# A change to a kernel

A Trainium2 kernel in raw Bass. Each change is traced through the code before it is run; then its result is given, and at the end why.

## The inputs

From the reference program:

~~~python
D_MODEL = 2048
BATCH = 1
SEQ = 256
DEPTH = 1
MEM_LEN = 256
MLA_HEADS = 8
MLA_NOPE_DIM = 128
MLA_ROPE_DIM = 64
MLA_QK_DIM = MLA_NOPE_DIM + MLA_ROPE_DIM
MLA_V_DIM = 128
MLA_Q_RANK = 512
MLA_KV_RANK = 256
SB_HEADS = 8
SB_HEAD_DIM = 128
MLA_OUT = MLA_HEADS * MLA_V_DIM
SB_OUT = SB_HEADS * SB_HEAD_DIM
D_MIX = MLA_OUT + SB_OUT
IN_SPLITS = (MLA_Q_RANK,
             MLA_Q_RANK + MLA_KV_RANK,
             MLA_Q_RANK + MLA_KV_RANK + MLA_ROPE_DIM,
             MLA_Q_RANK + MLA_KV_RANK + MLA_ROPE_DIM + SB_OUT,
             MLA_Q_RANK + MLA_KV_RANK + MLA_ROPE_DIM + 2 * SB_OUT)
IN_COLS = MLA_Q_RANK + MLA_KV_RANK + MLA_ROPE_DIM + 3 * SB_OUT
MEM_HEADS = 4
MEM_HEAD_DIM = 128
N_GROUPS = 4
EXPERTS_PER_GROUP = 8
N_EXPERTS = N_GROUPS * EXPERTS_PER_GROUP
TOP_K = 2
D_EXPERT = 512
Q_BLOCK = 128
ROPE_THETA = 10000.0
EPS = 1e-6
kernel_name = "hymba_mla_stickbreaking_hiermoe_block"
~~~

The reference program's inputs, by name, type and shape:

~~~text
x: float32 [1, 256, 2048]
mem: float32 [1, 256, 2048]
positions: int32 [1, 256]
norm_mix: float32 [1, 2048]
w_in: float32 [1, 2048, 3904]
norm_q_lat: float32 [1, 512]
w_q_b: float32 [1, 512, 1536]
norm_kv_lat: float32 [1, 256]
w_kv_b: float32 [1, 256, 2048]
norm_mla_out: float32 [1, 1024]
norm_sb_out: float32 [1, 1024]
w_out: float32 [1, 2048, 2048]
norm_mem_x: float32 [1, 2048]
norm_mem_src: float32 [1, 2048]
w_mem_q: float32 [1, 2048, 512]
w_mem_kv: float32 [1, 2048, 1024]
w_mem_o: float32 [1, 512, 2048]
norm_ffn: float32 [1, 2048]
w_group: float32 [1, 2048, 4]
b_group: float32 [1, 4]
w_expert_router: float32 [1, 2048, 32]
b_expert: float32 [1, 32]
w_gate: float32 [1, 32, 2048, 512]
w_up: float32 [1, 32, 2048, 512]
w_down: float32 [1, 32, 512, 2048]
norm_final: float32 [2048]
~~~

## The kernel

This version passes the check below. Parts that the changes do not touch are left out, as marked.

~~~python
from contextlib import ExitStack
import concourse.bass as bass
from concourse import mybir
F32 = mybir.dt.float32
F32R = mybir.dt.float32r
I32 = mybir.dt.int32
U32 = mybir.dt.uint32
ALU = mybir.AluOpType
ACT = mybir.ActivationFunctionType
AX = mybir.AxisListType.X
P = 128
SEQ, D = 256, 2048
TT = SEQ // P
KD = D // P
# ... lines 15 to 19 left out
FE = 512
SLOTS = 32
NJ = P // SLOTS
MAX_PASSES = SEQ // SLOTS
FIRST_PIECES = [(0, 2), (2, 4), (4, 8)]
AHEAD = 3
# ... lines 26 to 30 left out
RING = 4
# ... lines 32 to 38 left out
Q_LAT, KV_LAT, SB_Q, SB_K, SB_V, Q_PE, Q_NOPE, K_NOPE, V_MLA = 0, 1, 2, 4, 6, 8, 9, 11, 13
MEM_K, MEM_V, W_OUT, MEM_Q, MEM_O, CHUNKS = 15, 16, 17, 25, 26, 30
def chunk_tiles(c):
# ... lines 42 to 47 left out
    return MEM_HEADS if c >= MEM_O else KD
# ... lines 49 to 51 left out
for _c in range(CHUNKS):
    if _c == W_OUT:
        UNITS += [(_c + g, i) for i0, i1 in ((0, 3), (3, 4)) for g in range(2) for i in range(i0, i1)]
    elif _c != W_OUT + 1:
        UNITS += [(_c, i) for i in range(chunk_tiles(_c) // UK)]
POS = {unit: n for n, unit in enumerate(UNITS)}
# ... lines 58 to 61 left out
MEM_UNITS = [(c, i) for c in (MEM_K, MEM_V) for i in range(KD // UK)]
# ... lines 63 to 66 left out
SPLITS = [("mix", KD), ("q", 4), ("kv", 2), ("mem", KD), ("out", KD), ("memx", KD)]
# ... lines 68 to 72 left out
SPLIT_K = dict(SPLITS)
# ... lines 74 to 80 left out
def layer(nc, x, mem, positions, norm_mix, w_in, norm_q_lat, w_q_b, norm_kv_lat, w_kv_b,
          norm_mla_out, norm_sb_out, w_out, norm_mem_x, norm_mem_src, w_mem_q, w_mem_kv,
          w_mem_o, norm_ffn, w_group, b_group, w_expert_router, b_expert, w_gate, w_up,
          w_down, norm_final, out):
    ctx = ExitStack()
    sems = {}
    def S(name):
        if name not in sems:
            sems[name] = ctx.enter_context(nc.semaphore(name))
        return sems[name]
    with ctx:
        base = nc.sbuf_base + (-nc.sbuf_base) % 64
        at = [base]
        limit = nc.sbuf_usable_end
        def place(name, shape, dt=F32, offset=None):
            size = 4
            for s in shape[1:]:
                size *= s
            if offset is None:
                offset = at[0]
                at[0] += size + (-size) % 64
            assert offset + size <= limit, (name, offset + size, limit)
            return nc.alloc_sbuf_tensor_at(name, shape, dt, offset=offset)
        x_res = place("x_res", [P, TT, D])
        a_hi_at = at[0]
        a_hi = place("a_hi", [P, KD, SEQ], F32R)
        a_lo_at = at[0]
        a_lo = place("a_lo", [P, KD, SEQ], F32R)
        w_at = at[0]
        w_raw = place("w_raw", [P, RING, UK, UN])
        w_hi = place("w_hi", [P, RING, UK, UN], F32R)
        w_lo = place("w_lo", [P, RING, UK, UN], F32R)
        nat = place("nat", [P, 2, TT, UN])
        km_at = at[0]
        km_t = place("km_t", [P, MEM_HEADS, SEQ])
        v_mem = place("v_mem", [P, TT, UN])
        ident = place("ident", [P, P])
        ones = place("ones", [P, P])
        above_at = at[0]
        above = place("above", [P, P])
        sb_mask_at = at[0]
        sb_mask = place("sb_mask", [P, BLK])
        mla_mask_at = at[0]
        mla_mask = place("mla_mask", [P, BLK])
        before = sb_mask[:, 0:P]
        g_nat_at = at[0]
        g_nat = place("g_nat", [86, P])
        g_t = place("g_t", [P, 86])
        g_ffn = place("g_ffn", [P, KD])
        sums = place("sums", [P, 16])
        rstd = place("rstd", [P, 16])
        rope_cs = place("rope_cs", [P, 2, TT, ROPE // 2])
        small = place("small", [P, 64])
        hot_0 = place("hot_0", [P, TT, SLOTS])
        minus_half = place("minus_half", [P, TT])
        iota32 = place("iota32", [P, SLOTS])
        gate_w = place("gate_w", [P, 2, TT])
        rel = place("rel", [P, 2, TT])
        chunk_ss = place("chunk_ss", [P, TT, 4])
        head_ss = place("head_ss", [P, TT, 2, HEADS])
        head_junk = place("head_junk", [P, HD])
        n_iter = place("n_iter", [P, 4], I32)
        pos_i = place("pos_i", [P, TT], I32)
        e_at = at[0]
        qsb_t = place("qsb_t", [P, HEADS, SEQ])
        ksb_t = place("ksb_t", [P, HEADS, SEQ])
        v_sb = place("v_sb", [P, TT, HEADS * HD])
        q_t = place("q_t", [P, HEADS, SEQ])
        qpe_t = place("qpe_t", [P, HEADS // 2, SEQ])
        k_at = at[0]
        k_t = place("k_t", [P, HEADS, SEQ])
        kpe_t = place("kpe_t", [P, SEQ])
        v_mla = place("v_mla", [P, TT, HEADS * HD])
        o_at = at[0]
        o_cat = place("o_cat", [P, TT, D])
        c_q = place("c_q", [P, TT, Q_RANK])
        c_kv = place("c_kv", [P, TT, KV_RANK + ROPE])
        mem_junk = place("mem_junk", [P, D], offset=km_at)
        mem_sb = place("mem_sb", [P, TT, D], offset=o_at)
        cq_hi = place("cq_hi", [P, 4, SEQ], F32R, offset=k_at)
# ... lines 161 to 167 stand in the diff
        a2_hi = place("a2_hi", [P, KD, SEQ], F32R, offset=e_at)
        a2_lo = place("a2_lo", [P, KD, SEQ], F32R, offset=e_at + 16 * 1024)
        at[0] -= (Q_RANK + KV_RANK + ROPE) * TT * 4
        p_mla = place("p_mla", [P, 2, BLK])
        pt_mla = place("pt_mla", [P, BLK])
        sb_e = place("sb_e", [P, BLK])
        sb_l = place("sb_l", [P, BLK])
        sb_b = place("sb_b", [P, 2, BLK])
        sb_m = place("sb_m", [P, BLK])
        row_m = place("row_m", [P, HEADS, TT])
        row_n = place("row_n", [P, HEADS, TT])
        row_s = place("row_s", [P, HEADS, TT])
        row_r = place("row_r", [P, HEADS, TT])
        pm = place("pm", [P, 2, 2, SEQ], offset=a_hi_at + 12 * 1024)
        pmt = place("pmt", [P, 2, 2, 2, P], offset=a_hi_at + 4096)
        mrow = place("mrow", [P, 4, MEM_HEADS, TT], offset=a_hi_at + 8192)
        o_mem = place("o_mem", [P, TT, UN], offset=w_at + 48 * 1024)
        memo_lo = place("memo_lo", [P, MEM_HEADS, SEQ], F32R, offset=w_at + 52 * 1024)
        h_t = place("h_t", [P, 2, 4, SEQ], offset=a_hi_at + 4096)
        end_at = e_at + 80 * 1024
        junk1 = place("junk1", [P, UN], offset=end_at + 6144)
        junk2 = place("junk2", [P, UN], offset=a_hi_at + 12 * 1024)
        w_r = place("w_r", [P, KD, 36], offset=end_at)
        b_r = place("b_r", [P, 36], offset=end_at + 2304)
        rt = place("rt", [P, 800], offset=end_at + 2496)
        top_i = place("top_i", [P, 2, TT, 8], U32, offset=end_at + 5696)
        xe = place("xe", [P, KD, SLOTS], offset=end_at)
        x_slots = place("x_slots", [P, UN], offset=end_at + 2048)
        x_slots_0 = place("x_slots_0", [P, UN], offset=sb_mask_at)
        y_sb = place("y_sb", [P, UN], offset=end_at + 4096)
        comb_0 = place("comb_0", [P, TT, SLOTS], offset=g_nat_at)
        hot = place("hot", [P, TT, SLOTS], offset=g_nat_at + 256)
        hot_f = place("hot_f", [P, 2, TT, SLOTS], offset=above_at)
        turned_6 = place("turned_6", [P, TT + 1, P], offset=mla_mask_at)
        comb = place("comb", [P, TT, NJ, SLOTS], offset=end_at + 6144)
        sg = place("sg", [P, P], offset=end_at + 6144 + 1024)
        act = place("act", [P, P], offset=end_at + 6144 + 1536)
        g_fin = place("g_fin", [P, D], offset=e_at)
        squares = place("squares", [P, UN], offset=w_at)
        squares_v = place("squares_v", [P, UN], offset=w_at + 2048)
        x_gain = place("x_gain", [P, BY_GAIN, UN], offset=w_at + 4096)
        comb_t, act_t = turned_6[:, 0:TT, :], turned_6[:, TT, :]
        h_nat = place("h_nat", [P, TT, KD, P], offset=a_hi_at)
        ps = [ctx.enter_context(nc.psum_tensor(f"ps{i}", [P, 512], F32)) for i in range(8)]
        def unit_src(c, i):
            rows = slice(i * UK * P, (i + 1) * UK * P)
            def cols(w, n0, n=UN):
                return w[0, rows, n0:n0 + n].rearrange("(k p) n -> p k n", p=P)
            def headed(w, width, h0, nh, lo, hi):
                return w[0, rows, h0 * width:(h0 + nh) * width].rearrange(
                    "(k p) (h c) -> p k h c", p=P, c=width)[:, :, :, lo:hi]
            if MEM_K <= c <= MEM_V:
                return [cols(w_mem_kv, (c - MEM_K) * UN)]
            if c < Q_PE:
                n0 = {Q_LAT: 0, KV_LAT: Q_RANK}.get(c, Q_RANK + KV_RANK + ROPE + (c - SB_Q) * UN)
                return [cols(w_in, n0, chunk_cols(c))]
            if c == Q_PE:
                return [headed(w_q_b, HD + ROPE, 0, HEADS, HD, HD + ROPE)]
            if c < K_NOPE:
                return [headed(w_q_b, HD + ROPE, 4 * (c - Q_NOPE), 4, 0, HD)]
            if c < V_MLA:
                return [headed(w_kv_b, 2 * HD, 4 * (c - K_NOPE), 4, 0, HD)]
            if c < W_OUT:
                return [headed(w_kv_b, 2 * HD, 4 * (c - V_MLA), 4, HD, 2 * HD)]
            if c < MEM_Q:
                q, g = divmod(c - W_OUT, 2)
                rows = slice((g * HEADS + i * UK) * P, (g * HEADS + (i + 1) * UK) * P)
                return [w_out[0, rows, q * UN:(q + 1) * UN].rearrange("(k p) n -> p k n", p=P)]
            if c == MEM_Q:
                return [cols(w_mem_q, 0)]
            return [cols(w_mem_o, (c - MEM_O) * UN)]
        def chunk_out(c):
            if c in BY_VECTOR:
                return S("chunk_added"), BY_VECTOR.index(c) + 1
            return S("chunk_copied"), sum(1 for d in range(c + 1) if d not in BY_VECTOR)
        def turned_dst(c):
            if c == MEM_K:
                return km_t[:, :, :]
            if c in (SB_Q, SB_Q + 1):
                return qsb_t[:, 4 * (c - SB_Q):4 * (c - SB_Q) + 4, :]
            if c in (SB_K, SB_K + 1):
                return ksb_t[:, 4 * (c - SB_K):4 * (c - SB_K) + 4, :]
            if c in (Q_NOPE, Q_NOPE + 1):
                return q_t[:, 4 * (c - Q_NOPE):4 * (c - Q_NOPE) + 4, :]
            if c == Q_PE:
                return qpe_t[:, :, :]
            if c in (K_NOPE, K_NOPE + 1):
                return k_t[:, 4 * (c - K_NOPE):4 * (c - K_NOPE) + 4, :]
            return qsb_t[:, 0:4, :]
        qm_t = qsb_t
        bank0 = {}
        n = 0
        for c in TURNED:
            bank0[c] = n
            n += 1 if c == KV_LAT else 2
        def turn_bank(m):
            return 4 + m % (2 if bank0[KV_LAT] <= m < bank0[MEM_K] else 4)
        def turn_free(m):
            if m < bank0[KV_LAT]:
                return m - 3
            return m - 1 if m < bank0[MEM_K] else bank0[MEM_K]
        def acc_bank(c):
            if c in (MEM_K, MEM_V):
                return 2
            return 2 * ((c - W_OUT) % 2) if c >= W_OUT else 2 * (c % 2)
        def bank_user(c):
            return {MEM_K: V_MLA, MEM_V: MEM_K, W_OUT: V_MLA + 1, W_OUT + 1: MEM_V}.get(c, c - 2)
        SS_MEM, SS_X, SS_Q, SS_KV, SS_A, SS_B, SS_X1, SS_X2, = range(0, 16, 2)
        block = ctx.enter_context(nc.Block())
        @block.sync
        def _(sp):
            def load_small():
                for gain, r0, rows in ((norm_mem_src, 16, 16), (norm_mem_x, 32, 16),
                                       (norm_q_lat, 48, 4), (norm_kv_lat, 52, 2), (norm_mla_out, 54, 8),
                                       (norm_sb_out, 62, 8), (norm_ffn, 70, 16)):
                    sp.dma_start(g_nat[r0:r0 + rows, :], gain[0].rearrange("(k p) -> k p", p=P)
                                 ).then_inc(S("gains_loaded"), 16)
                for t in range(TT):
                    sp.dma_start(pos_i[:, t:t + 1], positions[0, t * P:(t + 1) * P].rearrange(
                        "(p a) -> p a", a=1)).then_inc(S("pos_loaded"), 16)
                sp.dma_start(g_ffn[:, :], norm_ffn[0].rearrange("(p k) -> p k", k=KD)).then_inc(
                    S("ffn_gain_loaded"), 16)
            def early_piece(n):
                if n == 0:
                    sp.wait_ge(S("split_turned"), SPLIT0["memx"] // 2)
                    sp.wait_ge(S("head_squared"), 4 * HEADS)
                if n < 8:
# ... lines 295 to 301 stand in the diff
                    if j == 2 and side == 0:
                        sp.wait_ge(S("w_used"), START[MEM_Q])
                    cols = slice(side * D // 2, (side + 1) * D // 2)
                    sp.dma_start((down0, down1)[j // 2][:, j % 2, cols],
                                 w_down[0, 0, j * P:(j + 1) * P, cols]).then_inc(
                                     S(f"down_loaded{j}"), 16)
            for u, (c, i) in enumerate(UNITS):
                if u < X_PARTS:
                    cols = slice(u * D // X_PARTS, (u + 1) * D // X_PARTS)
                    sp.dma_start(x_res[:, :, cols], x[0, :, cols].rearrange("(t p) d -> p t d", p=P)
                                 ).then_inc(S(f"x_loaded{u}"), 16)
                if u == RING:
                    load_small()
                if u >= RING:
                    sp.wait_ge(S("w_split"), u - RING + 1)
                dst = w_raw[:, u % RING, :, 0:chunk_cols(c)]
                (src,) = unit_src(c, i)
                if len(src.shape) == 4:
                    for k in range(UK):
                        sp.dma_start(dst[:, k, :].rearrange("p (h c) -> p h c", h=src.shape[2]),
                                     src[:, k]).then_inc(S(f"w_loaded{u % RING}"), 16)
                else:
                    sp.dma_start(dst, src).then_inc(S(f"w_loaded{u % RING}"), 16)
                if u in EARLY_AT:
                    early_piece(EARLY_AT.index(u))
            def load_gate_up(e, side, used=None, halves=(0, 1), sides=(0, 1)):
                wg = w_gate[0, e].rearrange("(p k) f -> p (k f)", k=KD)
                wu = w_up[0, e].rearrange("(p k) f -> p (k f)", k=KD)
                half = KD // 2 * FE
                for b in halves:
                    if used is not None:
# ... lines 333 to 341 stand in the diff
                    if used is not None:
                        sp.wait_ge(S(f"down_used{b}"), used)
                    for jj in range(2):
                        sp.dma_start(dst[:, jj, :], wd[:, 2 * b + jj, :]).then_inc(
                            S(f"down_loaded{2 * b + jj}"), 16)
            sp.wait_ge(S("w_used"), START[MEM_O])
            load_gate_up(0, 0, halves=(0,), sides=(1,))
            sp.wait_ge(S("mem_scored"), 4)
            load_gate_up(0, 0, halves=(0,), sides=(0,))
            sp.wait_ge(S("w_split"), len(UNITS))
            load_gate_up(1, 1, halves=(0,), sides=(0,))
            sp.wait_ge(S("w_used"), len(UNITS))
            load_gate_up(1, 1, halves=(0,), sides=(1,))
            load_gate_up(1, 1, halves=(1,))
            for n, (k0, k1) in enumerate(FIRST_PIECES):
                if k1 < KD // 2:
                    sp.wait_ge(S("first_used"), n + 1)
# ... lines 359 to 365 stand in the diff
            load_down(1, 1)
            load_gate_up(AHEAD, AHEAD % 2, AHEAD - 1, halves=(0,))
            load_down(AHEAD - 1, AHEAD - 1)
            load_gate_up(AHEAD, AHEAD % 2, AHEAD - 1, halves=(1,))
            load_down(AHEAD, AHEAD)
# ... lines 371 to 377 stand in the diff
            with sp.If(total > EXPERTS):
# ... lines 379 to 385 stand in the diff
            sp.wait_ge(S("gu_used1"), total_1)
            sp.dma_start(g_fin[:, :], norm_final.rearrange("(a d) -> a d", a=1).to_broadcast([P, D])
                         ).then_inc(S("final_gain_loaded"), 16)
            for made, need, t, f in (("final", 2, 0, 0), ("final", NJ, 0, 1), ("final_scaled", 2, 1, 0)):
                sp.wait_ge(S(made), need)
                cols = slice(f * D // 2, (f + 1) * D // 2)
                sp.dma_start(out[0, t * P:(t + 1) * P, cols], x_res[:, t, cols]).then_inc(
                    S("stored"), 16)
            sp.wait_ge(S("final"), NJ + 1)
            sp.wait_ge(S("final_scaled"), BY_GAIN)
            cols = slice(D // 2, D)
            sp.dma_start(out[0, P:2 * P, cols], x_res[:, 1, cols]).then_inc(S("stored"), 16)
            sp.wait_ge(S("stored"), 16 * 2 * TT)
        @block.tensor
        def _(pe):
            def split_turn(name, src, k_from=0, k_to=None):
                k0, kn = SPLIT0[name], SPLIT_K[name]
                for kk in range(k_from // 2, (kn if k_to is None else k_to) // 2):
                    b = k0 // 2 + kk
                    if bank_before(b) is not None:
                        pe.wait_ge(S("split_lo"), 2 * bank_before(b) + 2)
                    if name == "mix" and kk % 2 == 0:
                        pe.wait_ge(S(f"x_loaded{kk // 2}"), 16)
                    for i in range(2):
                        for t in range(TT):
                            k = 2 * kk + i
                            mm = pe.transpose(ps[SPLIT_BANK[b]][:, i * SEQ + t * P:i * SEQ + (t + 1) * P],
                                              src[:, t, k * P:(k + 1) * P], ident[:, :])
                    mm.then_inc(S("split_turned"), 1)
            def out_turn(n):
                p, b = OUT_PAIRS[n], SPLIT0["out"] // 2 + n
                pe.wait_ge(S("o_copied"), 2 * (p % 4) + 2)
                if n < 6:
                    pe.wait_ge(S("split_lo"), 2 * bank_before(b) + 2)
                for i in range(2):
                    for t in range(TT):
                        k = 2 * p + i
                        mm = pe.transpose(ps[SPLIT_BANK[b]][:, i * SEQ + t * P:i * SEQ + (t + 1) * P],
                                          o_cat[:, t, k * P:(k + 1) * P], ident[:, :])
                mm.then_inc(S("split_turned"), 1)
            def project_units(c, units, a0=0, hi=a_hi, lo=a_lo):
                kn, n = chunk_tiles(c), chunk_cols(c)
                acc = [ps[acc_bank(c) + t] for t in range(TT)]
                for i in units:
                    if i == 0 and c >= 2:
                        pe.wait_ge(*chunk_out(bank_user(c)))
                    u = POS[(c, i)]
                    pe.wait_ge(S("w_rounded"), u + 1)
                    pe.wait_ge(S("w_split"), u + 1)
                    for j in range(UK):
                        k = i * UK + j
                        for t in range(TT):
                            xh = hi[:, a0 + k, t * P:(t + 1) * P]
                            xl = lo[:, a0 + k, t * P:(t + 1) * P]
                            wh, wl = w_hi[:, u % RING, j, 0:n], w_lo[:, u % RING, j, 0:n]
                            pe.matmul(acc[t][:, 0:n], xh, wh, start=(k == 0), stop=False)
                            pe.matmul(acc[t][:, 0:n], xh, wl, start=False, stop=False)
                            mm = pe.matmul(acc[t][:, 0:n], xl, wh, start=False, stop=(k == kn - 1))
                    mm.then_inc(S("w_used"), 1)
            def keep_running(bank, n):
                for _ in range(n):
                    pe.matmul(ps[bank][:, 0:P], ident[:, :], ident[:, :], start=True, stop=True)
            def project(c, a0=0, hi=a_hi, lo=a_lo):
                project_units(c, range(chunk_tiles(c) // UK), a0, hi, lo)
            def turn(c):
                j = TURNED.index(c)
                if c in (KV_LAT, Q_PE):
                    pe.wait_ge(S("roped"), 1 if c == KV_LAT else 2)
                else:
                    pe.wait_ge(*chunk_out(c))
                for b in range(1 if c == KV_LAT else 2):
                    m = bank0[c] + b
                    bank = ps[turn_bank(m)]
                    if m >= 4:
                        pe.wait_ge(S("turn_copied"), turn_free(m))
                    for i in range(1 if c == KV_LAT else 2):
                        for t in range(TT):
                            f = 2 * b + i
                            mm = pe.transpose(bank[:, i * SEQ + t * P:i * SEQ + (t + 1) * P],
                                              nat[:, j % 2, t, f * P:(f + 1) * P], ident[:, :])
# ... lines 466 to 470 left out
            for kk in range(2):
                split_turn("mix", x_res, 2 * kk, 2 * kk + 2)
            for i in range(KD // UK):
                pe.wait_ge(S("split_lo"), 2 * i + 2)
                project_units(Q_LAT, [i])
                for kk in MIX_TURNS[i]:
                    split_turn("mix", x_res, 2 * kk, 2 * kk + 2)
# ... lines 478 to 501 left out
            for n, (c, i) in enumerate(LATENT):
# ... lines 503 to 506 left out
                if n < KD // 2:
# ... lines 508 to 552 left out
            def values(h):
# ... lines 554 to 557 left out
                for m, (ready, w, v) in enumerate((("probs_copied", pt_mla, v_mla),
# ... lines 559 to 571 left out
            pe.wait_ge(S("split_lo"), SPLIT0["mem"] + KD)
# ... lines 573 to 609 left out
            pe.wait_ge(S("split_lo"), SPLIT0["memx"] + KD - 4)
            project_units(MEM_Q, range(0, 3), 0, a2_hi, a2_lo)
            pe.wait_ge(*chunk_out(MEM_Q - 1))
            split_turn("memx", x_res, KD - 4, KD)
# ... lines 614 to 670 left out
            pe.wait_ge(S("split_lo"), SPLIT0["memx"] + KD)
# ... lines 672 to 683 left out
            mem_scores(1)
            mem_values(0, 1)
            memo_turn(0)
            mem_turn(1, 0)
            mem_turn(1, 1)
            mem_values(1, 0)
            mem_values(1, 1)
            pe.wait_ge(*chunk_out(MEM_Q - 1))
            pe.wait_ge(S("memo_lo"), 1)
            project_tile(MEM_O, 0, 0, a_hi, memo_lo)
            memo_turn(1)
            project_tile(MEM_O, 1, 0, a_hi, memo_lo).then_inc(S("tile_made"), 1)
            project_tile(MEM_O + 1, 0, 0, a_hi, memo_lo)
            project_tile(MEM_O + 1, 1, 0, a_hi, memo_lo).then_inc(S("tile_made"), 1)
            pe.wait_ge(S("memo_lo"), 2)
            for q in range(2):
                for i in range(2):
                    project_tile(MEM_O + q, i, 1, a_hi, memo_lo)
            def router_turn(q):
                pe.wait_ge(*chunk_out(MEM_O + q))
                for b in range(2):
                    if q >= 1:
                        pe.wait_ge(S("h_copied"), 4 * q - 2 + 2 * b)
                    for i in range(2):
                        for t in range(TT):
                            k = 4 * q + 2 * b + i
                            mm = pe.transpose(ps[4 + b][:, i * SEQ + t * P:i * SEQ + (t + 1) * P],
                                              x_res[:, t, k * P:(k + 1) * P], ident[:, :])
                    mm.then_inc(S("h_turned"), 1)
            def router_logits(q):
                pe.wait_ge(S("h_copied"), 4 * q + 4)
                for i in range(4):
                    k = 4 * q + i
                    for t in range(TT):
                        mm = pe.matmul(ps[6 + t][:, 0:36], h_t[:, q % 2, i, t * P:(t + 1) * P],
                                       w_r[:, k, :], start=(k == 0), stop=(k == KD - 1))
                mm.then_inc(S("logits"), 1)
            pe.wait_ge(S("router_loaded"), 4 * 16)
            router_turn(0)
            for q in (2, 3):
                project_units(MEM_O + q, [0], lo=memo_lo)
                router_turn(q - 1)
                project_units(MEM_O + q, [1], lo=memo_lo)
                router_logits(q - 2)
            router_turn(3)
            router_logits(2)
            router_logits(3)
            keep_running(1, 12)
            pe.wait_ge(S("chosen"), 1)
            sel = rt[:, 528:528 + TT * EXPERTS]
            pe.wait_ge(*chunk_out(CHUNKS - 1))
            pe.matmul(ps[2][:, 0:TT * EXPERTS], before, sel, start=True, stop=False)
            pe.matmul(ps[2][:, EXPERTS:TT * EXPERTS], ones[:, :], sel[:, 0:EXPERTS], start=False,
                      stop=True).then_inc(S("ranked"), 1)
            pe.matmul(ps[3][:, 0:EXPERTS], ones[:, :], sel[:, 0:EXPERTS], start=True, stop=False)
            pe.matmul(ps[3][:, 0:EXPERTS], ones[:, :], sel[:, EXPERTS:TT * EXPERTS], start=False,
                      stop=True).then_inc(S("counted"), 1)
            def gather(n, first=False):
                if first:
                    pe.wait_ge(S("h_copied"), 16)
                else:
                    pe.wait_ge(S("hot_ready"), n + 1)
                    pe.wait_ge(S("xe_ready"), n)
                for t in range(TT):
                    if first:
                        pe.wait_ge(S("hot_0_ready"), t + 1)
                    for g in range(NJ):
                        if first:
                            h, rows = hot_0[:, t, :], x_res[:, t, :].rearrange(
                                "q (p k) -> q k p", k=KD)[:, 4 * g:4 * g + 4, :]
                        else:
                            h, rows = hot[:, t, :], h_nat[:, t, 4 * g:4 * g + 4, :].rearrange(
                                "p k d -> p (k d)")
                        mm = pe.matmul(ps[4][g * SLOTS:(g + 1) * SLOTS, :], h, rows,
                                       start=(t == 0), stop=(t == TT - 1))
                mm.then_inc(S("gathered"), 1)
            def gather_turn(n, slots=x_slots):
                pe.wait_ge(S("slots_copied"), n + 1)
                for j in range(NJ):
                    mm = pe.transpose(ps[4][:, j * P:(j + 1) * P], slots[:, j * P:(j + 1) * P],
# ... lines 764 to 780 stand in the diff
                mm.then_inc(S(f"gu_used{b}"), 1)
            def combine(t, g):
                rows = slice(g * SLOTS, (g + 1) * SLOTS)
                return pe.matmul(ps[g][:, :], turned_6[rows, t, :], y_sb[rows, :], start=True, stop=True)
            def expert(n, side, loads, m=None):
                for b in range(2):
                    if m is not None:
                        if b == 0:
                            pe.wait_ge(S("y_copied"), n)
                        else:
                            pe.wait_ge(S("y_added"), TT * m + 1)
                        for g in range(NJ):
                            mm = combine(b, g)
                        mm.then_inc(S("combined"), 1)
                    if b == 0:
                        pe.wait_ge(S("xe_ready"), n + 1)
                        if m is not None:
                            pe.wait_ge(S("act_ready"), n)
                    gate_up(b, side, loads, first=m is None)
                if m is None:
                    for t in range(TT):
                        pe.wait_ge(S(f"h_ready{t}"), 1)
                gather(n + 1)
                gather_turn(n + 1)
                pe.wait_ge(S("comb_ready"), TT * (n + 1))
                pe.wait_ge(S("act_ready"), n + 1)
                if m is not None:
                    pe.wait_ge(S("bank6_copied"), n)
                for t in range(TT):
                    mm = pe.transpose(ps[6][:, t * P:(t + 1) * P],
                                      comb[:, t].rearrange("p g s -> p (g s)"), ident[:, :])
                pe.transpose(ps[6][:, TT * P:(TT + 1) * P], act[:, :], ident[:, :]).then_inc(
                    S("bank6_turned"), 1)
                pe.wait_ge(S("bank6_copied"), n + 1)
                if m is not None:
                    pe.wait_ge(S("y_copied"), n)
                project_down(n)
                if m is not None:
                    pe.wait_ge(S("y_added"), TT * m + TT)
            def project_down(n):
                for b, w in enumerate((down0, down1)):
                    for jj in range(2):
                        j = 2 * b + jj
                        pe.wait_ge(S(f"down_loaded{j}"), 16 * (n + 1) + 16)
                        for g in range(NJ):
                            mm = pe.matmul(ps[7][g * SLOTS:(g + 1) * SLOTS, :],
                                           act_t[:, j * SLOTS:(j + 1) * SLOTS],
                                           w[:, jj, g * UN:(g + 1) * UN],
                                           start=(j == 0), stop=(j == NJ - 1))
                    mm.then_inc(S(f"down_used{b}"), 1)
            def last_expert(n, loads, m):
                def residual(g):
                    pe.matmul(ps[g][:, :], ident[:, :], x_res[:, 0, g * UN:(g + 1) * UN], start=True,
                              stop=False)
                for b in range(2):
                    pe.wait_ge(*((S("y_copied"), n) if b == 0 else (S("y_added"), TT * m + 1)))
                    for g in range(NJ):
                        mm = combine(b, g)
                    mm.then_inc(S("combined"), 1)
                    if b == 0:
                        pe.wait_ge(S("xe_ready"), n + 1)
                        pe.wait_ge(S("act_ready"), n)
                    gate_up(b, 1, loads)
                pe.wait_ge(S("y_added"), TT * m + TT)
                residual(0)
                pe.wait_ge(S("comb_ready"), TT * (n + 1))
                pe.wait_ge(S("act_ready"), n + 1)
                pe.wait_ge(S("bank6_copied"), n)
                for t in range(TT):
                    mm = pe.transpose(ps[6][:, t * P:(t + 1) * P],
                                      comb[:, t].rearrange("p g s -> p (g s)"), ident[:, :])
                pe.transpose(ps[6][:, TT * P:(TT + 1) * P], act[:, :], ident[:, :]).then_inc(
                    S("bank6_turned"), 1)
                for g in range(1, NJ):
                    residual(g)
                pe.wait_ge(S("bank6_copied"), n + 1)
                project_down(n)
                pe.wait_ge(S("y_copied"), n + 1)
                for g in range(NJ):
                    rows = slice(g * SLOTS, (g + 1) * SLOTS)
# ... lines 861 to 866 left out
            gather(0, first=True)
# ... lines 868 to 879 left out
        def _(sc):
# ... lines 881 to 901 left out
            def split_head(name, g0, used=0, a0=0, hi=a_hi, k_from=0, k_to=None):
                k0, kn = SPLIT0[name], SPLIT_K[name]
                if used:
                    sc.wait_ge(S("w_used"), used)
                for k in range(k_from, kn if k_to is None else k_to):
                    b = (k0 + k) // 2
# ... lines 908 to 920 left out
            def chunk_copy(c, dst, col=None):
                sc.wait_ge(S("w_used"), DONE[c])
                for t in range(TT):
                    ins = sc.activation(dst(t), ps[acc_bank(c) + t][:, 0:chunk_cols(c)], ACT.Copy,
# ... lines 925 to 945 left out
            for kk in range(KD // 2):
                split_head("mix", 0, k_from=2 * kk, k_to=2 * kk + 2)
                rounded(kk + 1)
# ... lines 949 to 959 left out
            for c in range(Q_LAT, Q_PE):
# ... lines 961 to 965 left out
                elif c == KV_LAT:
# ... lines 967 to 971 left out
                elif c < SB_V:
# ... lines 973 to 986 left out
            for n, (c, i) in enumerate(LATENT):
                rounded(POS[(c, i)] + RING)
                if n < KD // 2:
# ... lines 990 to 1012 left out
            for i in range(HEADS + 1):
# ... lines 1014 to 1025 left out
                if i < HEADS:
# ... lines 1027 to 1038 left out
                    for t, cols in enumerate((slice(0, P), slice(P, BLK))):
# ... lines 1040 to 1124 left out
            for t in range(TT):
                sc.activation(h_nat[:, t], x_res[:, t, :].rearrange("q (p k) -> q k p", k=KD), ACT.Copy,
# ... lines 1127 to 1131 left out
            def slots_copy(n, first=False):
                sc.wait_ge(S("gathered"), n + 1)
                if not first:
                    sc.wait_ge(S("slots_turned"), n)
                dst = x_slots_0 if first else x_slots
                sc.activation(dst[:, :], ps[4][:, :], ACT.Copy).then_inc(S("slots_copied"), 1)
            def expert(n, m=None):
                sc.wait_ge(S("gu_used1"), n + 1)
# ... lines 1140 to 1151 left out
            slots_copy(0, first=True)
# ... lines 1153 to 1160 left out
            sc.wait_ge(S("gu_used1"), last + 1)
# ... lines 1162 to 1188 left out
        def _(ve):
# ... lines 1190 to 1203 left out
            def split_rest(name, g0, a0=0, hi=a_hi, lo=a_lo, k_from=0, k_to=None):
                k0, kn = SPLIT0[name], SPLIT_K[name]
                for k in range(k_from, kn if k_to is None else k_to):
                    b, i = (k0 + k) // 2, k % 2
                    ve.wait_ge(S("split_hi"), k0 + k - i + 2)
# ... lines 1209 to 1222 left out
            def copy_turned(c):
                dst = None if c == KV_LAT else turned_dst(c)
                for b in range(1 if c == KV_LAT else 2):
# ... lines 1226 to 1230 left out
                    else:
                        ve.tensor_copy(dst[:, 2 * b:2 * b + 2, :].rearrange("p h t -> p (h t)"),
# ... lines 1233 to 1250 left out
            rt_a = place("rope_tmp", [P, 4, 256], offset=e_at + 80 * 1024)
            ve.wait_ge(S("gains_copied"), 1)
            for kk in range(KD // 2):
                split_rest("mix", 0, k_from=2 * kk, k_to=2 * kk + 2)
                split_w(kk + 1)
# ... lines 1256 to 1264 left out
            turns = place("rope_turns", [P, TT, ROPE // 2], offset=e_at + 84 * 1024)
# ... lines 1266 to 1303 left out
            for n, (c, i) in enumerate(LATENT):
                split_w(POS[(c, i)] + RING)
                if n < KD // 2:
# ... lines 1307 to 1372 left out
            for g, col in enumerate((SS_A, SS_B)):
# ... lines 1374 to 1592 left out
            def gained(n):
                ve.wait_ge(S("slots_turned"), n + 1)
                for g in range(NJ):
                    gb = g_ffn[:, 4 * g:4 * g + 4].rearrange("p (k a) -> p k a", a=1)
                    bank = ps[4][:, :].rearrange("p (j g s) -> p j g s", j=4, g=NJ)
                    ins = ve.tensor_tensor(xe[:, 4 * g:4 * g + 4, :], bank[:, :, g, :],
# ... lines 1599 to 1606 left out
            def expert(n, m=None):
# ... lines 1608 to 1632 left out
                ve.wait_ge(S("gu_used1"), n + 1)
# ... lines 1634 to 1789 left out
_INS = ["x", "mem", "positions", "norm_mix", "w_in", "norm_q_lat", "w_q_b", "norm_kv_lat", "w_kv_b",
        "norm_mla_out", "norm_sb_out", "w_out", "norm_mem_x", "norm_mem_src", "w_mem_q", "w_mem_kv",
        "w_mem_o", "norm_ffn", "w_group", "b_group", "w_expert_router", "b_expert", "w_gate", "w_up",
# ... lines 1793 to 1809 left out
~~~

## The check

Each version is built for the chip and then run in the instruction-level simulator with its race detector on. The run must end, and the outputs must be finite and agree with the reference within bounds. A version can fail by a data race, a semaphore race, a deadlock, NaN or inf, wrong values, a read of memory that it has not written, or a refusal by the build. The simulator fills memory that was never written with NaN and refuses most reads of bytes that still belong to an earlier tile. The race detector takes semaphore waits and drains, with what follows from them, as order. Queue order serves between TensorE's matmuls and transposes, except in the row-tile case below; on another engine it does not order a compute instruction's write after an earlier compute instruction's read, whatever the distance. It also counts as data races, when nothing orders them, two engines on one PSUM bank and 32-partition quadrant, reads included; two matmuls from different row tiles of one tiling mode into one bank and quadrant; and two Pool instructions in which different Q7 cores both read or both write the same 16 partitions, the cores being counted from each operand's start partition. A wait on an engine's compute instruction covers its earlier compute instructions. Most reads of SBUF or PSUM bytes last written under another tensor's name are refused, padding included.

## Change 1, to the kernel above

~~~diff
--- before.py
+++ after.py
@@ -161,7 +161,7 @@
         cq_lo = place("cq_lo", [P, 4, SEQ], F32R, offset=k_at + 4096)
         ckv_hi = place("ckv_hi", [P, 2, SEQ], F32R, offset=at[0])
         ckv_lo = place("ckv_lo", [P, 2, SEQ], F32R, offset=at[0] + 2048)
-        gu = [place("gu0", [P, 2, 2, KD // 2, FE], offset=e_at),
+        gu = [place("gu0", [P, 2, KD, FE], offset=e_at),
               place("gu1", [P, 2, 2, KD // 2, FE], offset=w_at)]
         down0 = place("down0", [P, 2, D], offset=e_at + 4 * 16 * 1024)
         down1 = place("down1", [P, 2, D], offset=a_lo_at)
@@ -295,7 +295,7 @@
                     m, k = n // 4, 2 * (n % 4)
                     w = (w_gate, w_up)[m][0, 0].rearrange("(p k) f -> p (k f)", k=KD)
                     k0 = KD // 2 + k
-                    sp.dma_start(gu[0][:, 1, m, k:k + 2, :].rearrange("p k f -> p (k f)"),
+                    sp.dma_start(gu[0][:, m, k0:k0 + 2, :].rearrange("p k f -> p (k f)"),
                                  w[:, k0 * FE:(k0 + 2) * FE]).then_inc(S("gu_loaded01"), 16)
                 else:
                     j, side = divmod(n - 8, 2)
@@ -333,9 +333,16 @@
                         sp.wait_ge(S(f"gu_used{b}"), used)
                     for m in sides:
                         w = (wg, wu)[m]
-                        sp.dma_start(gu[side][:, b, m].rearrange("p k f -> p (k f)"),
+                        dst = gu[1][:, b, m] if side else gu[0][:, m, b * KD // 2:(b + 1) * KD // 2]
+                        sp.dma_start(dst.rearrange("p k f -> p (k f)"),
                                      w[:, b * half:(b + 1) * half]).then_inc(
                                          S(f"gu_loaded{side}{b}"), 16)
+            def load_whole(e, used):
+                sp.wait_ge(S("gu_used1"), used)
+                for m, w in enumerate((w_gate, w_up)):
+                    sp.dma_start(gu[0][:, m].rearrange("p k f -> p (k f)"),
+                                 w[0, e].rearrange("(p k) f -> p (k f)", k=KD)).then_inc(
+                                     S("gu_loaded00"), 16)
             def load_down(e, used=None):
                 wd = w_down[0, e].rearrange("(j p) d -> p j d", p=P)
                 for b, dst in enumerate((down0, down1)):
@@ -359,7 +366,7 @@
                 else:
                     sp.wait_ge(S("gu_used0"), 1)
                 for m, w in enumerate((w_gate, w_up)):
-                    sp.dma_start(gu[0][:, 0, m, k0:k1, :].rearrange("p k f -> p (k f)"),
+                    sp.dma_start(gu[0][:, m, k0:k1, :].rearrange("p k f -> p (k f)"),
                                  w[0, 2].rearrange("(p k) f -> p (k f)", k=KD)[:, k0 * FE:k1 * FE]
                                  ).then_inc(S("gu_loaded00"), 16)
             load_gate_up(2, 0, 1, halves=(1,))
@@ -371,7 +378,10 @@
             with sp.Fori(0, (EXPERTS - AHEAD - 1) // 2) as i:
                 for m in range(2):
                     e = 2 * i + AHEAD + 1 + m
-                    load_gate_up(e, (AHEAD + 1 + m) % 2, 2 * i + AHEAD + m)
+                    if (AHEAD + 1 + m) % 2:
+                        load_gate_up(e, 1, 2 * i + AHEAD + m)
+                    else:
+                        load_whole(e, 2 * i + AHEAD + m)
                     load_down(e, 2 * i + AHEAD + 1 + m)
             sp.wait_ge(S("routed"), 1)
             total = sp.value_load(n_iter[0:1, 0:1], min_val=EXPERTS, max_val=MAX_PASSES * EXPERTS)
@@ -379,7 +389,10 @@
                 with sp.Fori(EXPERTS - 1, total - 1, EXPERTS) as before_:
                     with sp.Fori(0, EXPERTS // 2) as i:
                         for side in range(2):
-                            load_gate_up(2 * i + side, side, before_ + 2 * i + side)
+                            if side:
+                                load_gate_up(2 * i + 1, 1, before_ + 2 * i + 1)
+                            else:
+                                load_whole(2 * i, before_ + 2 * i)
                             load_down(2 * i + side, before_ + 2 * i + 1 + side)
             total_1 = sp.value_load(n_iter[0:1, 1:2], min_val=EXPERTS - 1,
                                     max_val=MAX_PASSES * EXPERTS - 1)
@@ -764,17 +777,21 @@
                                       ident[:, :])
                 mm.then_inc(S("slots_turned"), 1)
             def gate_up(b, side, loads, first=False):
-                more = 0
-                if side == 0:
-                    more = 96 if b == 1 else 0 if first else 32 * (len(FIRST_PIECES) - 1)
-                pe.wait_ge(S(f"gu_loaded{side}{b}"), 32 * loads + more)
+                if side == 1:
+                    pe.wait_ge(S(f"gu_loaded1{b}"), 32 * loads)
+                elif b == 0:
+                    pe.wait_ge(S("gu_loaded00"),
+                               32 * loads + (0 if first else 32 * (len(FIRST_PIECES) - 1)))
+                else:
+                    pe.wait_ge(S("gu_loaded01"), 128 if first else 128 + 32)
                 for kk in range(KD // 2):
                     k = b * (KD // 2) + kk
                     for j in range(NJ):
                         mm = pe.matmul(
                             ps[5][j * SLOTS:(j + 1) * SLOTS, 0:2 * P].rearrange(
                                 "s (m f) -> s m f", m=2),
-                            xe[:, k, :], gu[side][:, b, :, kk, j * P:(j + 1) * P],
+                            xe[:, k, :], (gu[1][:, b, :, kk] if side else gu[0][:, :, k])[
+                                :, :, j * P:(j + 1) * P],
                             start=(k == 0), stop=(k == KD - 1))
                     if first and k + 1 in (FIRST_PIECES[0][1], FIRST_PIECES[1][1]):
                         mm.then_inc(S("first_used"), 1)
~~~

### Trace

1. The diff, hunk by hunk.
- Hunk 1: `gu0` goes from `[P, 2, 2, KD // 2, FE]` (b, m, kk, f) to `[P, 2, KD, FE]` (m, k, f), at `e_at`.
- Hunk 2: `early_piece` writes `gu[0][:, m, k0:k0 + 2, :]`; semaphore `gu_loaded01`.
- Hunk 3: `load_gate_up` reindexes its side-0 `dst`. New `load_whole` waits on `gu_used1`, issues two DMAs, increments `gu_loaded00` only.
- Hunk 4: the `FIRST_PIECES` loads of expert 2 write `gu[0][:, m, k0:k1, :]`.
- Hunks 5 and 6: even experts in both SP loops use `load_whole`.
- Hunk 7: `gate_up` gets new waits on `gu_loaded00` and `gu_loaded01` and a reindexed moving operand into `ps[5]`.

2. Layout in bytes. KD = 16, FE = 512; one k row is 2 KiB, and `gu0` stays 64 KiB, ending where `down0` begins (`e_at + 4 * 16 * 1024`).
- Old: (b0,m0) 0-16 KiB, (b0,m1) 16-32, (b1,m0) 32-48, (b1,m1) 48-64.
- New: (m0,b0) 0-16, (m0,b1) 16-32, (m1,b0) 32-48, (m1,b1) 48-64.
The two middle blocks swap places. Other tensors on those bytes:
- `a2_hi` 0-16 KiB, `a2_lo` 16-32 KiB (`offset=e_at + 16 * 1024`, 16 × 256 × 4 bytes).
- `qsb_t` 0-8, `ksb_t` 8-16, `v_sb` 16-24, `q_t` 24-32, `qpe_t` 32-36, `k_t` 36-44, `kpe_t` 44-45, `v_mla` 45-53, `o_cat` and `mem_sb` 53-69.

3. Where do the early pieces land? For n < 8: m = n // 4, k0 = 8 + 2(n % 4). The offset is (16m + k0) × 2 KiB.
- n = 0: 16-20 KiB; n = 1: 20-24; n = 2: 24-28; n = 3: 28-32.
- n = 4: 48-52; n = 7: 60-64.
Before the change n = 0..3 wrote 32-48 KiB, which holds only attention tensors. Now n = 0..3 cover all of `a2_lo`. Pieces 4..7 keep their bytes.

4. What guards those writes? Only, at n == 0, `sp.wait_ge(S("split_turned"), SPLIT0["memx"] // 2)` and `sp.wait_ge(S("head_squared"), 4 * HEADS)`. The splits before "memx" total 16 + 4 + 2 + 16 + 16 = 54 tiles, two per increment of `split_turned`, so the wait is for 27. The definition of `SPLIT0` is left out; its use as `k0` in `split_turn` gives this count. The value 27 means the "out" transposes of `o_cat` are finished and counts no "memx" transpose. Together with the `head_squared` wait, that frees 32-64 KiB and says nothing about later use of 16-32 KiB.

5. Is `a2_lo` live after that point? The PE lines read:
`pe.wait_ge(S("split_lo"), SPLIT0["memx"] + KD - 4)`
`project_units(MEM_Q, range(0, 3), 0, a2_hi, a2_lo)`
So the MEM_Q projection reads `xl = lo[:, a0 + k, ...]` from `a2_lo` after the vector engine's "memx" split has written it. Those writes follow the "memx" transposes, which are increments 28 to 35 of `split_turned`. All of this comes after the value 27 that SP waits on. The vector call that names `a2_lo` as `lo` is left out; the wait on `split_lo` directly above the read shows the producer.

6. Does another SP wait order the pieces after those reads? `EARLY_AT` is left out, so the unit index u of each piece is not visible. In the unit loop SP waits only on `w_split >= u - RING + 1`. That says a weight unit was split, at most RING units behind u.
- Pieces 0..3 are the first four of sixteen pieces, eight gate/up and eight down.
- Piece 12 (j = 2, side 0) carries `sp.wait_ge(S("w_used"), START[MEM_Q])`, because `down1` lies on `a_lo`. Pieces are therefore issued while W_OUT chunks may still be running, before MEM_Q starts. Pieces 0..3 come earlier still.
- The passing code states the guard needed for 16-32 KiB: `sp.wait_ge(S("w_used"), START[MEM_O])` stands before `load_gate_up(0, 0, halves=(0,), sides=(1,))`, whose old target was (b0,m1), exactly `a2_lo`. That wait comes after the loop that issues the early pieces.
No printed wait puts pieces 0..3 after the MEM_Q reads.

7. Could the pieces be ordered before the `a2_lo` writes instead? A wait on `gu_loaded01` ahead of the split would do that. The Trainium skill, "DMA: Bandwidth & Descriptors", states that only the full completion increment shows the data has landed. The printed wait on `gu_loaded01` is in `gate_up`, in the expert phase, long after MEM_Q. The DMA writes to 16-32 KiB are thus unordered against the vector writes of `a2_lo` and the PE reads of it. If the pieces land first, the split overwrites expert 0's gate weights for k = 8..15, and nothing reloads them. If they land later, MEM_Q reads weights in place of `a2_lo`. Either way two unordered accesses touch the same bytes: a data race.

8. The remaining loads of expert 0. Side 1, half 0 now writes k = 0..7 of m = 1, 32-48 KiB, after the `w_used` wait; attention has finished with those bytes by step 4. Side 0, half 0 writes 0-16 KiB as before, after `mem_scored >= 4`. The slice `b * KD // 2:(b + 1) * KD // 2` gives 0:8 and 8:16, which matches `half` = 4096 elements. Both close.

9. Counts on `gu_loaded00`. Expert 0 gives 32; expert 2 gives 3 pieces × 2 × 16 = 96, total 128; each `load_whole` adds 32.
- Waits: expert 0 `32 * 1`; expert 2 `64 + 64 = 128`; expert 4 `96 + 64 = 160`; expert 30 `32 * 16 + 64 = 576`, against 128 + 14 × 32 = 576.
- Each wait is the full count at that point. The next increments wait on PE progress (`first_used`, `gu_used1`), so no foreign increment fills a count.

10. Counts on `gu_loaded01`. Eight early pieces give 128, equal to the old `32 + 96`. `load_gate_up(2, 0, 1, halves=(1,))` brings 160, and nothing adds more. From expert 4 on, the wait at 160 passes at once. The data is covered by the b = 0 wait on `gu_loaded00`, earlier on the PE queue, since `load_whole` carries all 16 k rows.

11. Reuse in `load_whole`. For i = 0, m = 0: e = 4, `gu_used1 >= 3`, so experts 0..2 have finished both halves, including expert 2's reads of `gu0`. For i = 13: e = 30, wait 29 covers expert 28. The dropped `gu_used0` wait is implied, because the b = 1 matmuls complete after the b = 0 ones; the Trainium skill, "TensorE: Matmul & The Clock Gate", gives matmuls completing in program order. Expert 2's b = 1 needs only loads already issued, so no cycle forms. In the extra passes, `before_ + 2 * i` = 31 covers expert 30.

12. Legality. The matmul operand `gu[0][:, :, k][:, :, j * P:(j + 1) * P]` is [P, 2, 128] with an m step of 16 × 512 = 8192 elements, below the 32768 that overflows the step field. The `load_whole` DMA moves 8192 contiguous fp32 per partition on SP with no cast, over 128 partitions.

13. Weighing. The semaphore counts, the reuse waits and the operands close. The one fault is the swapped block: early pieces 0..3 write `a2_lo`'s bytes under a guard meant for attention tensors. It is met around the W_OUT and MEM_Q phase, before any expert runs. A refusal for bytes written under another name needs a later read, and the split's write onto DMA-written bytes is likely to come first. The forecast is a data race, with the refused read second.

Verdict before the run: it fails with a data race (chance of passing: 4 in 100).

### Result

The version read memory that it had not written, or went out of bounds.

~~~text
RuntimeError: Attempt to read data for sbuf tensor gu0_97 (id: 54) accessed memory that's potentially conflicting with
  - a2_lo_102 (line 103, 
~~~

## Trying a fix

Steps 3 and 7 found this fault. The refused tensor `gu0_97` (id 54) holds gate rows 8..15 from early pieces 0..3; `a2_lo_102`, whose entry (line 103) is cut, names the split that overwrote them. Early pieces must stay in 32-64 KiB, now entirely `w_up`.

~~~diff
--- before.py
+++ after.py
@@ -293,9 +293,9 @@
                     sp.wait_ge(S("head_squared"), 4 * HEADS)
                 if n < 8:
-                    m, k = n // 4, 2 * (n % 4)
-                    w = (w_gate, w_up)[m][0, 0].rearrange("(p k) f -> p (k f)", k=KD)
-                    k0 = KD // 2 + k
-                    sp.dma_start(gu[0][:, m, k0:k0 + 2, :].rearrange("p k f -> p (k f)"),
-                                 w[:, k0 * FE:(k0 + 2) * FE]).then_inc(S("gu_loaded01"), 16)
+                    k0 = 2 * n
+                    w = w_up[0, 0].rearrange("(p k) f -> p (k f)", k=KD)
+                    sp.dma_start(gu[0][:, 1, k0:k0 + 2, :].rearrange("p k f -> p (k f)"),
+                                 w[:, k0 * FE:(k0 + 2) * FE]).then_inc(
+                                     S(f"gu_loaded0{n // 4}"), 16)
                 else:
                     j, side = divmod(n - 8, 2)
@@ -353,5 +353,5 @@
                             S(f"down_loaded{2 * b + jj}"), 16)
             sp.wait_ge(S("w_used"), START[MEM_O])
-            load_gate_up(0, 0, halves=(0,), sides=(1,))
+            load_gate_up(0, 0, halves=(1,), sides=(0,))
             sp.wait_ge(S("mem_scored"), 4)
             load_gate_up(0, 0, halves=(0,), sides=(0,))
@@ -782,7 +782,7 @@
                 elif b == 0:
                     pe.wait_ge(S("gu_loaded00"),
-                               32 * loads + (0 if first else 32 * (len(FIRST_PIECES) - 1)))
+                               32 * loads + 48 + (0 if first else 32 * (len(FIRST_PIECES) - 1)))
                 else:
-                    pe.wait_ge(S("gu_loaded01"), 128 if first else 128 + 32)
+                    pe.wait_ge(S("gu_loaded01"), 80 if first else 80 + 32)
                 for kk in range(KD // 2):
                     k = b * (KD // 2) + kk
~~~

Piece n now writes 32 + 4n KiB, its bytes before the change, under the same guards. Gate rows 8..15 reach 16-32 KiB after `w_used >= START[MEM_O]`. Each semaphore gets 64 + 16 = 80 for expert 0; expert 2 brings them to 176 and 112, matching the waits. The new risk is a left-out wait on either count or a fault hidden until the experts ran. The equal byte order and recounted totals make a pass likely. Chance of passing: 90 in 100.

The patched version passed the check.

The pass confirms the new placement with its recounted waits, together and not hunk by hunk; the patched version was not run on a chip. It cures the fault and keeps `load_whole` and the early bytes. "names the split that overwrote them" goes too far: the message names a tensor, and the split is a likely reading of left-out lines. "must stay in 32-64 KiB" is too strong: later waits could also have protected 16-32 KiB.

## Why change 1 failed

The deciding rule is the check's: most reads of bytes last written under another tensor's name are refused, and `gate_up`'s matmul read of `gu0` is such a read. In the kernel before the change, 16-32 KiB was loaded only after `sp.wait_ge(S("w_used"), START[MEM_O])`, and the early pieces kept to 32-64 KiB.

By the code a chip is harmed too: either expert 0's gate weights or `a2_lo` is overwritten before use (not run on a chip; the lines that place the pieces, `EARLY_AT`, are left out, so this is inferred).

The trace in hindsight. Steps 3 to 6 found the collision, and their offsets and counts hold. The class went wrong in steps 7 and 13. Step 7 ends "Either way two unordered accesses touch the same bytes: a data race", although `EARLY_AT` and the vector waits were not visible; absence of order was assumed. Step 13 adds that "the split's write onto DMA-written bytes is likely to come first", assuming unchecked that this write would be reported as a race between two tensor names. The run passed that write; the message does not say why. Step 13 also placed the failure "before any expert runs"; the message names a read of `gu0`, whose only printed reader is `gate_up` in the expert phase.

Step 7's own two branches gave the answer. Pieces first: `gate_up` reads `gu0` bytes last written as `a2_lo`. Pieces last: MEM_Q reads `a2_lo` bytes last written as `gu0`. The check's printed rule refuses both, and that is the outcome if the unseen lines order the two writes. Step 2's list omits `cq_hi` and `cq_lo` at `k_at` and `g_fin` at `e_at`, without effect. The run of the patched version showed no second fault.

To carry over. When a hand-placed tensor's axes are reordered, recompute each staged load's byte range against the other names placed there and check that its wait comes after the last use of those that hold the bytes before it, and that those that take the bytes later are written only after its own reads. Where two names collide and both orders end in a read of the other name's bytes, expect the refused read if waits order the two writes and a race if nothing does, and do not assume absence of order where the ordering lines are not visible.
